# A change to a kernel

A Trainium2 kernel in raw Bass. Each change is traced through the code before it is run; then its result is given, and at the end why.

## The inputs

From the reference program:

~~~python
D_MODEL = 1024
BATCH = 1
SEQ = 256
DEPTH = 2
CHUNK = 64
N_MIXERS = 2
MLSTM_HEADS = 4
MLSTM_DK = 128
MLSTM_DV = 256
CONV_W = 4
POOL_WINDOWS = (2, 4, 8, 16)
POOL_GROUPS = 4
POOL_GW = D_MODEL // POOL_GROUPS
MEM_LEN = 256
XATTN_HEADS = 4
XATTN_HD = D_MODEL // XATTN_HEADS
D_FF = 4 * D_MODEL
N_A = (DEPTH + 1) // 2
N_B = DEPTH // 2
ALPHA = (2 * DEPTH) ** 0.25
BETA = (8 * DEPTH) ** -0.25
LN_EPS = 1e-5
DEPTH_2 = 1
N_DIFF_HEADS = 4
DIFF_HEAD_DIM = 64
DIFF_WIDTH = N_DIFF_HEADS * 2 * DIFF_HEAD_DIM
N_MLA_HEADS = 4
MLA_NOPE_DIM = 128
MLA_ROPE_DIM = 64
MLA_QK_DIM = MLA_NOPE_DIM + MLA_ROPE_DIM
MLA_V_DIM = 128
MLA_Q_RANK = 384
MLA_KV_RANK = 256
MLA_WIDTH = N_MLA_HEADS * MLA_V_DIM
MIX_WIDTH = DIFF_WIDTH + MLA_WIDTH
IN_WIDTH = 3 * DIFF_WIDTH + MLA_Q_RANK + MLA_KV_RANK + MLA_ROPE_DIM
IN_SPLITS = [DIFF_WIDTH, 2 * DIFF_WIDTH, 3 * DIFF_WIDTH,
             3 * DIFF_WIDTH + MLA_Q_RANK, 3 * DIFF_WIDTH + MLA_Q_RANK + MLA_KV_RANK]
N_MOD = 6
EPS = 1e-6
def setup_inputs(seed=0):
    out = dict(first_inputs(seed))
    for name, value in second_inputs(seed + 1).items():
        if name != "x":
            out[name + "_2"] = value
    return out
def setup_inputs(seed=0):
    import zlib
    import numpy as np
    out = dict(_drawn_inputs(seed))
    spreads = {}
    factors = {'mlstm_norm_g': 8.0,
     'pool_scale': 8.0,
     'mlp_b1': 6.071,
     'mlp_b2': 3.276,
     'lambda_q1_2': 3.104,
     'g_q_lat_2': 4.933}
    for name, (base, spread) in spreads.items():
        noise = np.random.default_rng([zlib.crc32(name.encode()), seed]).standard_normal(out[name].shape)
        drawn = base * np.exp(spread * noise) if base else spread * noise
        out[name] = __import__('jax').numpy.asarray(drawn.astype(out[name].dtype))
    for name, factor in factors.items():
        out[name] = (out[name] * factor).astype(out[name].dtype)
    return out
~~~

## The kernel

This version passes the check below. Parts that the changes do not touch are left out, as marked.

~~~python
import math
from contextlib import ExitStack
import numpy as np
import concourse.bass as bass
from concourse import mybir
F32 = mybir.dt.float32
F32R = mybir.dt.float32r
ACT = mybir.ActivationFunctionType
ALU = mybir.AluOpType
AX = mybir.AxisListType.X
ALPHA = 4 ** 0.25
LN_EPS = 1e-5
EPS = 1e-6
NEG = -1e30
NR = 4
NS = 4
CH = 2048
# ... lines 18 to 25 stand in the diff
        self.sem, self.at, self.n = sem, {}, 0
    def add(self, key):
        self.n += 1
        assert self.at.setdefault(key, self.n) == self.n, key
        return self.sem
    def __getitem__(self, key):
        assert key in self.at or not Count.known, key
        return self.sem, self.at.get(key, 1)
class Steps:
    def __init__(self, sem):
        self.sem, self.n = sem, 0
    def add(self):
        self.n += 1
        return self.sem
    def now(self):
        return self.sem, self.n
class Dry:
    def then_inc(self, sem, by=1):
        return self
# ... lines 45 to 50 left out
    def add(name, src, a, b):
        out.append((name, src, a, b))
# ... lines 53 to 56 left out
        for kh in range(2):
# ... lines 58 to 61 left out
        for kh in range(2):
# ... lines 63 to 108 left out
def qup_parts(w, raw):
    r = raw[:, 0:1152].rearrange("p (k h c) -> p k h c", k=3, h=2)
    o = w[:, 0:1536].rearrange("p (k c) -> p k c", k=3)
    part = lambda a: o[:, :, a:a + 128].rearrange("p k (h c) -> p k h c", h=2)
# ... lines 113 to 116 left out
def build_program(nc, I, out):
    ctx = ExitStack()
    with ctx:
        def sb(name, shape, dt=F32):
            return ctx.enter_context(nc.sbuf_tensor(name, shape, dt))
        def sem(name):
            return ctx.enter_context(nc.semaphore(name))
        counts = []
        def count(name):
            counts.append(Count(sem(name)))
            return counts[-1]
        RAW = [sb(f"raw{i}", [128, CH]) for i in range(NR)]
        WH = [sb(f"wh{i}", [128, CH], F32R) for i in range(NS)]
        WL = [sb(f"wl{i}", [128, CH], F32R) for i in range(NS)]
        X = sb("X", [128, 2, 1024])
        U = sb("U", [128, 2, 1024])
        S = sb("S", [128, 8, 256])
        XS = sb("XS", [128, 8, 512], F32R)
        XH, XL = XS[:, :, 0:256], XS[:, :, 256:512]
        KV = sb("KV", [128, 4096])
        FHT = sb("FHT", [128, 1280], F32R)
        FLT = sb("FLT", [128, 1280], F32R)
        AR = sb("AR", [128, 8800])
        FH = [FHT[:, 512 * i:512 * i + 512] for i in range(2)]
# ... lines 141 to 147 stand in the diff
        WB = [ctx.enter_context(nc.psum_tensor(f"WB{i}", [128, 512], F32)) for i in range(4)]
        sm_at = {}
        def cols(key, n):
            if key not in sm_at:
                a = max((b for _, b in sm_at.values()), default=0)
                sm_at[key] = (a, a + n)
                assert a + n <= 352
# ... lines 155 to 169 stand in the diff
        GH = FH[0][:, :].rearrange("p (k c) -> p k c", k=8)
        GL = FL[0][:, :].rearrange("p (k c) -> p k c", k=8)
        DT = [AR[:, 384 * n:384 * n + 384] for n in range(2)]
        SC = [AR[:, 768 + 384 * n:1152 + 384 * n] for n in range(2)]
        JK = AR[:, 1536:1792]
        UC = cols("uc", 72)
        MH = cols("mh", 2)
        CACT = cols("cact", 8)
# ... lines 178 to 185 left out
        WM = TMP[:, 1536:2624]
# ... lines 187 to 213 left out
        TR = BV[1][:, 256:384].rearrange("p (n t c) -> p n t c", n=2, t=2)
# ... lines 215 to 221 left out
        chunks = chunk_list(I)
        mms = [n for n, c in enumerate(chunks) if c[0][0] not in ("ada", "pool")]
        N = {c[0]: n for n, c in enumerate(chunks)}
        M = {chunks[n][0]: m for m, n in enumerate(mms)}
        s_raw = [sem(f"raw_in{i}") for i in range(NR)]
# ... lines 227 to 237 stand in the diff
            count("act_" + n) for n in "front mlstm y ln xa mlp pool mod mix ffn".split())
        dve_zero, dve_front, dve_mlstm, dve_y, dve_ln, dve_xa, dve_mlp, dve_mod, dve_mix, dve_ffn = (
            count("dve_" + n) for n in "zero front mlstm y ln xa mlp mod mix ffn".split())
        po_front, po_mlstm, po_ln, po_mod, po_mix = (
            count("po_" + n) for n in "front mlstm ln mod mix".split())
        act_own, dve_own, po_own = (sem(n + "_own") for n in ("act", "dve", "po"))
        def tensor(e):
            used, holder = [0], [None] * 4
            def bank(key):
                i = used[0] % 4
                used[0] += 1
                if holder[i] is not None:
                    e.wait_ge(*freed.get(holder[i], (dve_own, 1)))
                holder[i] = key
                bank_of[key] = WB[i]
                return WB[i]
            def fm(m, a, b, off, o, xh=XH, xl=XL, hi=None, lo=None):
                H, L = WH[m % NS], WL[m % NS]
                at = lambda k: slice(k * b + off, k * b + off + 128)
                e.wait_ge(*w_hi[m])
# ... lines 258 to 261 left out
                e.wait_ge(*w_lo[m])
# ... lines 263 to 269 left out
            def wide(m, key):
                H, L = WH[m % NS], WL[m % NS]
# ... lines 272 to 280 left out
            def tm(m, a, b, c0, c1, o, t, k0, start, stop, xh=XH, xl=XL, hi=None, lo=None, pick=None, amid=None):
                tk = slice(128 * t, 128 * t + 128)
                pick = pick or (lambda w, k: w[:, k * b + c0:k * b + c1])
                H, L = WH[m % NS], WL[m % NS]
# ... lines 285 to 320 left out
            def pair(s, names, cnt, free):
                ms = [M[n] for n in names]
                def part(n, t, w, x, ks, wait=None, start=False, stop=False):
                    for k in ks:
                        if wait:
                            wait(k)
                        f = e.matmul(YB[n][:, 256 * t:256 * t + 256], x[:, k, 128 * t:128 * t + 128],
                                     w[ms[n] % NS][:, 256 * k:256 * k + 256], start=start and k == 0,
                                     stop=stop and k == 7)
                    return f
                def first(n, t):
                    hi = ln_hi(s, t) if n == 0 else None
                    e.wait_ge(*w_hi[ms[n]])
                    part(n, t, WH, XH, range(4), hi, start=True)
                    e.wait_ge(*w_lo[ms[n]])
                    part(n, t, WL, XH, range(4))
                    part(n, t, WH, XH, range(4, 8), hi)
                    part(n, t, WL, XH, range(4, 8))
# ... lines 339 to 345 left out
                for n in range(2):
                    first(n, 1)
                    key = ("pair",) + names[n]
                    part(n, 1, WH, XL, range(8), ln_lo(s, 1) if n == 0 else None, stop=True).then_inc(cnt.add(key))
                    ends[ms[n]] = cnt[key]
            def turn_pair(key, src, ready, cnt):
                W = bank(key)
                e.wait_ge(*ready)
                for f in range(2):
                    for t in range(2):
                        p = e.transpose(W[:, 256 * f + 128 * t:256 * f + 128 * t + 128],
                                        src[:, 256 * t + 128 * f:256 * t + 128 * f + 128], IDN[:, :])
                p.then_inc(cnt.add(key))
            def turn(key, src, ks, cnt):
                W = bank(key)
# ... lines 361 to 393 stand in the diff
                        p = fm(m, 8, 256, 128 * f, W[:, 256 * f:256 * f + 256])
# ... lines 395 to 407 stand in the diff
                    e.wait_ge(*dve_front["gates"])
                    for k in range(8):
                        e.matmul(W[0:64, 0:256], GL[:, k, :], XH[:, k, :], start=False, stop=False)
                    for k in range(8):
                        p = e.matmul(W[0:64, 0:256], GH[:, k, :], XL[:, k, :], start=False, stop=k == 7)
                    p.then_inc(pe_front.add("gates"))
            def panel(name, j, cnt):
                Ws = [bank((name, j, t)) for t in range(2)]
                for kh in range(2):
                    m = M[name, j, kh]
                    for t in range(2):
                        p = tm(m, 4, 512, 0, 512, Ws[t][:, :], t, 4 * kh, kh == 0, kh == 1)
                        if kh == 1:
                            p.then_inc(cnt.add((name, j, t)))
                    if kh == 0:
                        p.then_inc(cnt.add((name, j, "half")))
                    ends[m] = cnt[(name, j, "half") if kh == 0 else (name, j, 1)]
            for j in range(4):
# ... lines 426 to 440 stand in the diff
            def mt_lo(k):
                if k % 2 == 0:
                    e.wait_ge(*dve_mlstm["mt", k // 2])
            def keys(j):
                m, W = M["mk", j], bank(("mk", j))
                for f in range(2):
                    p = fm(m, 8, 256, 128 * f, W[:, 256 * f:256 * f + 256],
                           hi=mt_hi if j == f == 0 else None, lo=mt_lo if j == f == 0 else None)
                p.then_inc(pe_mlstm.add(("mk", j)))
                ends[m] = pe_mlstm["mk", j]
            def head_a(h):
                W = bank(("mb", h))
                e.wait_ge(d_tab, 32)
                e.wait_ge(*dve_front["gm"])
# ... lines 455 to 457 left out
                e.wait_ge(*act_front["qc", 1])
# ... lines 459 to 461 left out
            def head_c(h):
                C = SC[h % 2]
                e.wait_ge(*dve_mlstm["sc", h])
                e.wait_ge(*act_front["vo", 1, 1])
# ... lines 466 to 510 left out
            def ln_hi(s, t, k0=0):
                def wait(k):
# ... lines 513 to 519 left out
            def ln_lo(s, t, k0=0):
                n = 4 if by_row(s) else 2
                def wait(k):
# ... lines 523 to 544 left out
                def turned(h):
                    W = bank(("xt", i, h))
                    P = halves(PB[h % 2])
                    e.wait_ge(*dve_xa["p", i, h])
                    for m in range(2):
                        for t in range(2):
                            p = e.transpose(W[:, 256 * m + 128 * t:256 * m + 128 * t + 128],
                                            P[:, t, 128 * m:128 * m + 128], IDN[:, :])
                    p.then_inc(pe_xa.add(("t", i, h)))
# ... lines 554 to 803 left out
            def xo(b):
                if b < 2:
                    hi = lambda t, k: e.wait_ge(*act_mix["xd", b])
                    lo = lambda t, k: e.wait_ge(*dve_mix["xd", b])
                else:
                    hi = lambda t, k: e.wait_ge(*act_mix["mo", 2 * b - 4 + k])
                    lo = lambda t, k: e.wait_ge(*dve_mix["mo", 2 * b - 4 + k])
# ... lines 811 to 833 left out
            def down(js):
                def free(t, nb):
                    return dve_mix["gated", 1, nb] if t else dve_ffn["u", 0] if nb else act_ffn["g", 0]
                rows("down", js[0], [("down", n) for n in js],
                     [(halves(FH[n % 2]), halves(FL[n % 2]), 0, lambda t, k, n=n: e.wait_ge(*act_ffn["h", n]),
# ... lines 839 to 851 left out
        def scalar(e):
            at, steps_ = [0], Steps(act_own)
            def hi_to(m):
                while at[0] < len(mms) and at[0] <= m:
                    k = at[0]
                    at[0] += 1
                    n = mms[k]
                    name, _, a, b = chunks[n]
                    raw, w = RAW[n % NR], WH[k % NS]
                    e.wait_ge(*landed(n))
                    if k >= NS:
                        e.wait_ge(*ends.get(k - NS, (act_own, 1)))
                    if name[0] == "qup":
                        for o, s in qup_parts(w, raw):
                            f = e.copy(o, s)
                    else:
                        f = e.copy(w[:, 0:a * b], raw[:, 0:a * b])
# ... lines 869 to 919 stand in the diff
                for t in range(2):
                    W = bank_of.get(("vo", j, t), WB[0])
                    e.wait_ge(*pe_front["vo", j, t])
# ... lines 923 to 926 left out
                    f.then_inc(act_front.add(("vo", j, t)))
                    freed["vo", j, t] = act_front["vo", j, t]
                if j == 0 or j == 2:
# ... lines 930 to 947 stand in the diff
                W = bank_of.get(("mk", j), WB[0])
                e.wait_ge(*pe_mlstm["mk", j])
                e.copy(KT[:, 2 * j:2 * j + 2, :], halves(W[:, :])).then_inc(act_mlstm.add(("mk", j)))
                freed["mk", j] = act_mlstm["mk", j]
            def head_a(h):
                D = DT[h % 2]
                if h == 0:
                    e.wait_ge(*dve_front["uc"])
# ... lines 956 to 965 left out
            def mem_values(j):
                hi_to(M["mv", j, 1] + 3)
                for t in range(2):
                    W = bank_of.get(("mv", j, t), WB[0])
                    e.wait_ge(*pe_mlstm["mv", j, t])
                    e.copy(VM[:, t, 512 * j:512 * j + 512], W[:, :]).then_inc(act_mlstm.add(("mv", j, t)))
# ... lines 972 to 983 left out
            def y_blocks(q):
                for t in range(2):
                    W = bank_of.get(("y", t, q), WB[0])
                    e.wait_ge(*pe_turn["y", t, q])
                    for n in range(4):
                        k = 4 * q + n
                        f = e.activation((XH[:, k] if q else YH[:, k])[:, 128 * t:128 * t + 128],
                                         W[:, 128 * n:128 * n + 128], ACT.Identity,
                                         scale=PC[:, C_NG + k:C_NG + k + 1])
# ... lines 993 to 1000 left out
            def norm(s, g, b, between, amid=None):
                for t in range(2):
                    tk = slice(128 * t, 128 * t + 128)
                    for q in range(4):
# ... lines 1005 to 1008 left out
                        for n, k in enumerate((2 * q, 2 * q + 1)):
                            f = e.activation(S[:, k, tk], W[:, 128 * n:128 * n + 128], ACT.Identity,
                                             bias=b(k), scale=g(k))
# ... lines 1012 to 1020 left out
            def ln(i, j, m):
# ... lines 1022 to 1030 left out
            def part(key, o, ready, cnt, done):
                e.wait_ge(*ready)
                for f in range(2):
                    p = e.copy(o[:, 256 * f:256 * f + 256], bank_of.get(key + (f,), WB[0])[:, 256:512])
                p.then_inc(cnt.add(done))
# ... lines 1036 to 1060 left out
                def turned(h):
                    W = bank_of.get(("xt", i, h), WB[0])
                    e.wait_ge(*pe_xa["t", i, h])
                    if h > 0:
                        e.wait_ge(*pe_xa["v", i, h - 1])
                    e.copy(PT, W[:, :]).then_inc(act_xa.add(("pt", i, h)))
                    freed["xt", i, h] = act_xa["pt", i, h]
# ... lines 1068 to 1322 left out
            for t in range(2):
# ... lines 1324 to 1326 left out
                cs = slice(512, 1024)
                e.wait_ge(*dve_ffn["out", t, 1])
                e.dma_start(out[0, 128 * t:128 * t + 128, cs], U[:, t, cs]).then_inc(d_out1, 16)
        def vector(e):
            at, steps_ = [0, 0], Steps(dve_own)
            def step(f):
                f.then_inc(steps_.add())
                e.wait_ge(*steps_.now())
            def lo_to(m):
                while at[0] < len(chunks) and at[1] <= m:
# ... lines 1337 to 1340 left out
                    if name[0] == "ada":
                        _, k, c = name
                        acc = MOD[:, 2048 * c:2048 * c + 2048]
                        e.wait_ge(*landed(n))
                        if k == 0 and c == 0:
                            e.wait_ge(*act_front["cact"])
                            e.wait_ge(d_mod, 16)
                        if k > 0:
                            e.wait_ge(*w_ada[N["ada", k - 1, c]])
                        e.scalar_tensor_tensor(acc, raw[:, :], CACT[:, k:k + 1], acc, ALU.mult, ALU.add
                                               ).then_inc(w_ada.add(n))
# ... lines 1352 to 1356 left out
                    H, L = WH[m_ % NS], WL[m_ % NS]
                    e.wait_ge(*w_hi[m_])
# ... lines 1359 to 1363 left out
                    f.then_inc(w_lo.add(m_))
            e.memset(GH.bitcast(F32), 0.0)
            e.memset(GL.bitcast(F32), 0.0).then_inc(dve_zero.add("gates"))
# ... lines 1367 to 1398 stand in the diff
                    step(e.tensor_scalar(QC[:, k, :], QP[:, k, 0:256], cw(0), None, ALU.mult))
                    for n in range(1, 4):
                        p = e.scalar_tensor_tensor(QC[:, k, :], QP[:, k, n:n + 256], cw(n), QC[:, k, :],
                                                   ALU.mult, ALU.add)
# ... lines 1403 to 1425 stand in the diff
            step(e.tensor_tensor_scan(G[1], G[3], G[2], 0.0, ALU.mult, ALU.add))
            e.wait_ge(*dve_zero["gt"])
            step(e.tensor_tensor(GT[0:4, :], G[0], G[1], ALU.subtract))
            e.tensor_tensor_scan(G[4], GT[0:4, :], GT[0:4, :], 0.0, ALU.max, ALU.max
# ... lines 1430 to 1438 stand in the diff
                    W = bank_of.get("uv", WB[0])
                    e.wait_ge(*pe_front["uv"])
                    e.tensor_copy(UC.rearrange("p (t c) -> p t c", t=2),
                                  W[:, 0:128].rearrange("p (t c) -> p t c", t=2)[:, :, 0:36]
                                  ).then_inc(dve_front.add("uc"))
# ... lines 1444 to 1456 stand in the diff
                    e.tensor_tensor(XL[:, 2 * q:2 * q + 2, :], S[:, 2 * q:2 * q + 2, :],
                                    XH[:, 2 * q:2 * q + 2, :].bitcast(F32), ALU.subtract
                                    ).then_inc(dve_mlstm.add(("mt", q)))
            def decays(h):
# ... lines 1461 to 1463 left out
                if h == 0:
                    e.wait_ge(d_tab, 32)
                    e.wait_ge(*act_front["qc", 1])
# ... lines 1467 to 1482 left out
            def head_c(h):
                for t in range(2):
                    Y, w = YB[(2 * h + t) % 4], cols(("hc", h, t), 4)
                    em = UC[:, 36 * t + 32 + h:36 * t + 33 + h]
# ... lines 1487 to 1526 left out
            def y_blocks(q):
                for t in range(2):
                    tk = slice(128 * t, 128 * t + 128)
                    W = bank_of.get(("y", t, q), WB[0])
                    e.wait_ge(*act_y["y", t, q])
                    for n in range(4):
                        k = 4 * q + n
                        H, L = (XH, XL) if q else (YH, YL)
# ... lines 1535 to 1544 left out
            def evac(s, t, q, g, b):
                tk = slice(128 * t, 128 * t + 128)
# ... lines 1547 to 1553 left out
                e.tensor_copy(XH[:, 2 * q:2 * q + 2, tk], S[:, 2 * q:2 * q + 2, tk]).then_inc(dve_ln.add(("hi", s, t, q)))
            def rms_low(s, t, q):
                tk = slice(128 * t, 128 * t + 128)
# ... lines 1557 to 1618 left out
                def first(self):
                    self.centre(0, 0)
                    self.centre(0, 1)
                    self.scale(0, 0)
                    self.scale(0, 1)
                def second(self):
                    self.head(1, 0)
                    self.head(1, 1)
                    self.centre(1, 0)
                    self.low(0, 0)
                    self.scale(1, 0)
                    self.low(0, 1)
                    self.centre(1, 1)
                    self.scale(1, 1)
                    self.low(1, 0)
                    self.low(1, 1)
# ... lines 1635 to 1738 left out
                e.tensor_copy(MC[:, :], bank_of.get("mod", WB[0])[:, 0:64].rearrange("p (n a) -> p n a", a=2)[:, :, 0]
                              ).then_inc(dve_mod.add("mcc"))
# ... lines 1741 to 1906 left out
            def gated(rows, cnt, n, t, h):
                cs = slice(512 * h, 512 * h + 512)
# ... lines 1909 to 1947 left out
            for t in range(2):
# ... lines 1949 to 1952 left out
                for h in range(2):
                    cs = slice(512 * h, 512 * h + 512)
                    e.scalar_tensor_tensor(U[:, t, cs], X[:, t, cs], cols(("rms", "out", t), 4)[:, 3:4], BV[gi][:, cs],
                                           ALU.mult, ALU.mult).then_inc(dve_ffn.add(("out", t, h)))
        def gpsimd(e):
            steps_, loads, users = Steps(po_own), [0], [None, None]
            def step(f):
                f.then_inc(steps_.add())
                e.wait_ge(*steps_.now())
            def bvec(name, src):
# ... lines 1963 to 1966 left out
                e.dma_start(BV[n][:, :], src.partition_broadcast(128)).then_inc(d_bv[n], 16)
                bv_of[name] = n, (d_bv[n], 16 * (loads[0] // 2 + (loads[0] % 2 if n == 0 else 0)))
                return bv_of[name]
# ... lines 1970 to 1996 stand in the diff
                    w = cols(("hc", h, t), 4)
                    e.wait_ge(*act_mlstm["sq", h, t])
                    step(e.tensor_scalar(w[:, 2:3], w[:, 2:3], 1 / 256, LN_EPS, ALU.mult, ALU.add))
# ... lines 2000 to 2022 left out
            e.dma_start(MOD[0:1, :], I["b_ada_2"][0].rearrange("(a c) -> a c", a=1)).then_inc(d_mod, 16)
            layer_norm(0, 0)
            layer_norm(0, 1)
            e.dma_start(WM, I["c_win"]).then_inc(d_wm, 16)
# ... lines 2027 to 2063 left out
        def sync(e):
            def load(n):
                if n >= NR:
                    before = chunks[n - NR][0]
                    e.wait_ge(*(w_ada[n - NR] if before[0] == "ada" else
                                pe_rows["pool", 1, 1] if before[0] == "pool" else w_lo[M[before]]))
                c = 0
                for src in parts(n):
                    size = math.prod(src.shape[1:])
                    dst = RAW[n % NR][:, c:c + size]
                    if len(src.shape) == 3:
# ... lines 2075 to 2087 stand in the diff
                    for dst, src in ((BV[0][:, :], I["c_alibi"]), (BV[1][:, 0:256], I["c_causal"]),
                                     (BV[1][:, 256:384], I["c_rope_t"]), (AR[:, 8192:8704], I["c_rope_f"])):
                        e.dma_start(dst, src).then_inc(d_tb, 16)
                    for k, x in enumerate(("q1", "q2", "k1", "k2")):
                        e.dma_start(LB[:, k, :], I[f"lambda_{x}_2"][0].partition_broadcast(128)).then_inc(d_lam, 16)
                load(n)
            for t in range(2):
                e.wait_ge(*dve_ffn["out", t, 0])
                e.dma_start(out[0, 128 * t:128 * t + 128, 0:512], U[:, t, 0:512]).then_inc(d_out0, 16)
            e.wait_ge(d_out0, 32)
            e.wait_ge(d_out1, 32)
# ... lines 2099 to 2104 left out
        Count.known = True
        block = ctx.enter_context(nc.Block())
        block.sync(sync)
        block.gpsimd(gpsimd)
# ... lines 2109 to 2114 stand in the diff
    c = {"c_idn": np.eye(128, dtype=f)}
    sel = np.zeros((4, 4, 128), f)
    for h in range(4):
        sel[h, h] = 1.0
    c["c_sel"] = sel.reshape(4, 512)
    c["c_msk"] = np.concatenate([np.where(p[None, :] >= p[:, None], 0.0, NEG), np.zeros((128, 128))], 1).astype(f)
    win = np.zeros((4, 256, 256), f)
    t = np.arange(256)
    for g, w in enumerate((2, 4, 8, 16)):
        inside = (t[None, :] >= t[:, None]) & (t[None, :] - t[:, None] < w)
        win[g] = inside / np.minimum(t + 1, w).astype(f)[None, :]
        win[g] -= np.eye(256, dtype=f)
    c["c_win"] = np.concatenate([np.concatenate([win[g, 0:128, 0:144], win[g, 128:256, 128:256]], 1)
                                 for g in range(4)], 1).astype(f)
    rel = (128 + p[:, None] - t[None, :]).astype(f)
    slopes = 2.0 ** (-8.0 * np.arange(1, 5, dtype=f) / 4)
    c["c_alibi"] = np.concatenate([np.where(rel >= 0, -s * rel, NEG) for s in slopes], 1).astype(f)
    c["c_causal"] = np.where(rel >= 0, 0.0, NEG).astype(f)
    inv = (f(10000.0) ** (-np.arange(0, 64, 2, dtype=f) / f(64))).astype(f)
    ang = (np.arange(256, dtype=f)[:, None] * inv[None, :]).astype(f)
    cos, sin = np.cos(ang).astype(f), np.sin(ang).astype(f)
# ... lines 2136 to 2152 stand in the diff
    build_program(nc, args, out)
    r = run_bass_kernel_spmd(nc, [arrays], core_ids=[0])
    return r.results[0]["out_0"]
~~~

## The check

Each version is built for the chip and then run in the instruction-level simulator with its race detector on. The run must end, and the outputs must be finite and agree with the reference within bounds. A version can fail by a data race, a semaphore race, a deadlock, NaN or inf, wrong values, a read of memory that it has not written, or a refusal by the build. The simulator fills memory that was never written with NaN and refuses most reads of bytes that still belong to an earlier tile. The race detector takes semaphore waits and drains, with what follows from them, as order. Queue order serves between TensorE's matmuls and transposes, except in the row-tile case below; on another engine it does not order a compute instruction's write after an earlier compute instruction's read, whatever the distance. It also counts as data races, when nothing orders them, two engines on one PSUM bank and 32-partition quadrant, reads included; two matmuls from different row tiles of one tiling mode into one bank and quadrant; and two Pool instructions in which different Q7 cores both read or both write the same 16 partitions, the cores being counted from each operand's start partition. A wait on an engine's compute instruction covers its earlier compute instructions. Most reads of SBUF or PSUM bytes last written under another tensor's name are refused, padding included.

## Change 1, to the kernel above

~~~diff
--- before.py
+++ after.py
@@ -18,8 +18,7 @@
 LAMBDA_INIT = 0.8 - 0.6 * math.exp(0.0)
 MIXER = ("k0 k2 y0 l0 v0 n0 a0 k1 z0 a1 b0 v1 q0 u0 c0 b1 e0 e1 c1 d0 k3 f0 d1 a2 g0 x0 q1 f1 r0 a3 b2 e2 "
          "c2 g1 b3 e3 f2 d2 c3 r1 f3 d3 g2 x1 g3").split()
-C_LNG, C_LNB, C_B1, C_NG, C_C = 32, 80, 128, 192, 200
-C_GM, C_GF, C_GQ, C_GK, C_GD = 256, 264, 272, 275, 277
+C_B1, C_NG, C_C, C_GM, C_GF, C_GQ, C_GK, C_GD, C_WG, C_GB = 32, 96, 104, 112, 120, 128, 131, 133, 134, 198
 class Count:
     known = False
     def __init__(self, sem):
@@ -141,7 +140,7 @@
         FL = [FLT[:, 512 * i:512 * i + 512] for i in range(2)]
         BV = [sb(f"bv{i}", [128, 1024]) for i in range(2)]
         IDN = sb("IDN", [128, 128])
-        PC = sb("PC", [128, 278])
+        PC = sb("PC", [128, 200])
         SM = sb("SM", [128, 352])
         BN = sb("BN", [128, 2, 16])
         YB = [ctx.enter_context(nc.psum_tensor(f"YB{i}", [128, 512], F32)) for i in range(4)]
@@ -155,15 +154,14 @@
             a, b = sm_at[key]
             return SM[:, a:b]
         halves = lambda w: w.rearrange("p (f c) -> p f c", f=2)
-        GRAW = BV[1][:, 768:832].rearrange("p (k c) -> p k c", k=8)
-        gb = cols("gb", 2)
+        GRAW = PC[:, C_WG:C_WG + 64].rearrange("p (k c) -> p k c", k=8)
+        gb = PC[:, C_GB:C_GB + 2]
         QP = AR[:, 0:8 * 260].rearrange("p (k c) -> p k c", k=8)
         QC = AR[:, 2080:2080 + 2048].rearrange("p (k c) -> p k c", k=8)
         V1 = AR[:, 4128:4128 + 2064].rearrange("p (t h c) -> p t h c", t=2, h=4)
         OG = AR[:, 6192:6192 + 2048].rearrange("p (t c) -> p t c", t=2)
         GT = AR[:, 8240:8240 + 256]
         MSK = AR[:, 8544:8800]
-        ROWS = QC.rearrange("p k c -> p (k c)")[:, 0:384].rearrange("p (r c) -> p r c", r=3)
         G = [BV[0][0:4, 256 * n:256 * n + 256] for n in range(4)] + [BV[1][0:4, 0:256]]
         CSEL = BV[1][0:4, 256:768]
         YH, YL = (w[:, 0:1024].rearrange("p (k c) -> p k c", k=4) for w in (FHT, FLT))
@@ -227,11 +225,13 @@
         parts = lambda n: chunks[n][1] if isinstance(chunks[n][1], list) else [chunks[n][1]]
         landed = lambda n: (s_raw[n % NR], 16 * sum(len(parts(i)) for i in range(n % NR, n + 1, NR)))
         ends, freed, bank_of, bv_of = {}, {}, {}, {}
-        d_idn, d_half, d_rows, d_gates, d_tab, d_mem, d_mod, d_wm, d_tb, d_lam, d_out0, d_out1 = (
-            sem("in_" + n) for n in "idn half rows gates tab mem mod wm tb lam out0 out1".split())
+        d_idn, d_cols, d_tab, d_mem, d_mod, d_wm, d_tb, d_lam, d_out0, d_out1 = (
+            sem("in_" + n) for n in "idn cols tab mem mod wm tb lam out0 out1".split())
+        d_xt = [sem(f"in_xt{q}") for q in range(4)]
+        d_first = [sem(f"in_first{q}") for q in range(3)] + [s_raw[0]]
         d_x = [sem(f"in_x{t}") for t in range(2)]
         d_bv = [sem(f"in_bv{n}") for n in range(2)]
-        w_hi, w_lo, w_half, w_ada, w_pool = (count(n) for n in "w_hi w_lo w_half w_ada w_pool".split())
+        w_hi, w_lo, w_hi0, w_lo0, w_ada, w_pool = (count(n) for n in "w_hi w_lo w_hi0 w_lo0 w_ada w_pool".split())
         pe_turn, pe_front, pe_mlstm, pe_rows, pe_xa, pe_mlp, pe_pool, pe_mod, pe_mix, pe_ffn = (
             count("pe_" + n) for n in "turn front mlstm rows xa mlp pool mod mix ffn".split())
         act_front, act_mlstm, act_y, act_ln, act_xa, act_mlp, act_pool, act_mod, act_mix, act_ffn = (
@@ -361,33 +361,37 @@
                 for n, k in enumerate(ks):
                     f = e.transpose(W[:, 128 * n:128 * n + 128], src(k), IDN[:, :])
                 f.then_inc(cnt.add(key))
-            e.wait_ge(d_idn, 16)
-            for t in range(2):
-                e.wait_ge(d_x[t], 16)
-                for q in range(2):
-                    turn(("x", t, q), lambda k: X[:, t, 128 * k:128 * k + 128], range(4 * q, 4 * q + 4), pe_turn)
+            def blocks(Ws, m, w, x, ks, start=False, stop=False):
+                for f in range(2):
+                    for k in ks:
+                        p = e.matmul(Ws[f], w[m % NS][:, 256 * k + 128 * f:256 * k + 128 * f + 128], x[:, k, :],
+                                     start=start and k == 0, stop=stop and k == 7)
+                return p
             def first():
-                Ws = [bank(("in", 0, f))[:, 0:256] for f in range(2)]
-                def part(w, x, kh, start=False, stop=False):
-                    for f in range(2):
-                        for k in range(4 * kh, 4 * kh + 4):
-                            p = e.matmul(Ws[f], w[0][:, 256 * k + 128 * f:256 * k + 128 * f + 128], x[:, k, :],
-                                         start=start and k == 0, stop=stop and k == 7)
-                    return p
-                for kh in range(2):
-                    e.wait_ge(*act_front["x", 1, kh])
-                    e.wait_ge(*(w_half["hi"] if kh == 0 else w_hi[0]))
-                    part(WH, XH, kh, start=True)
-                    e.wait_ge(*(w_half["lo"] if kh == 0 else w_lo[0]))
-                    part(WL, XH, kh)
-                for kh in range(2):
-                    e.wait_ge(*dve_front["x", 1, kh])
-                    p = part(WH, XL, kh, stop=True)
-                return p
+                Ws = [YB[f][:, 0:256] for f in range(2)]
+                for q in range(4):
+                    ks = range(2 * q, 2 * q + 2)
+                    e.wait_ge(*act_front["x", q])
+                    e.wait_ge(*(w_hi0[q] if q < 3 else w_hi[0]))
+                    blocks(Ws, 0, WH, XH, ks, start=True)
+                    e.wait_ge(*(w_lo0[q] if q < 3 else w_lo[0]))
+                    blocks(Ws, 0, WL, XH, ks)
+                    if q > 0:
+                        e.wait_ge(*dve_front["x", q - 1])
+                        blocks(Ws, 0, WH, XL, range(2 * q - 2, 2 * q))
+                e.wait_ge(*dve_front["x", 3])
+                return blocks(Ws, 0, WH, XL, range(6, 8), stop=True)
+            def second():
+                m, Ws = M["in", 1], [bank(("in", 1, f))[:, 0:256] for f in range(2)]
+                e.wait_ge(*w_hi[m])
+                blocks(Ws, m, WH, XH, range(8), start=True)
+                blocks(Ws, m, WH, XL, range(8))
+                e.wait_ge(*w_lo[m])
+                return blocks(Ws, m, WL, XH, range(8), stop=True)
             for j in range(4):
                 m = M["in", j]
-                if j == 0:
-                    p = first()
+                if j < 2:
+                    p = (first, second)[j]()
                 else:
                     W = bank(("in", j))
                     for f in range(2):
@@ -395,13 +399,7 @@
                 p.then_inc(pe_front.add(("in", j)))
                 ends[m] = pe_front["in", j]
                 if j == 0:
-                    W = bank("cols")
-                    e.wait_ge(d_rows, 16 * 11)
-                    for r in range(3):
-                        p = e.transpose(W[:, 128 * r:128 * r + 128], ROWS[:, r, :], IDN[:, :])
-                    p.then_inc(pe_front.add("cols"))
-                if j == 1:
-                    W = bank("gates")
+                    W = YB[2]
                     e.wait_ge(*act_front["gates"])
                     for k in range(8):
                         e.matmul(W[0:64, 0:256], GH[:, k, :], XH[:, k, :], start=k == 0, stop=False)
@@ -426,15 +424,11 @@
                 panel("vo", j, pe_front)
                 if j == 0:
                     W = bank("uv")
+                    e.wait_ge(d_idn, 16)
                     e.wait_ge(*act_front["em"])
                     for t in range(2):
                         p = e.transpose(W[:, 64 * t:64 * t + 64], GT[0:64, 128 * t:128 * t + 128], IDN[0:64, 0:64])
                     p.then_inc(pe_front.add("uv"))
-                if j == 1 or j == 2:
-                    e.wait_ge(d_mem, 16)
-                    for q in range(2):
-                        turn(("mem", j - 1, q), lambda k: U[:, j - 1, 128 * k:128 * k + 128],
-                             range(4 * q, 4 * q + 4), pe_turn)
             def mt_hi(k):
                 if k % 2 == 0:
                     e.wait_ge(*act_mlstm["mt", k // 2])
@@ -869,51 +863,46 @@
                     f.then_inc(w_hi.add(k))
             def wait_own():
                 e.wait_ge(*steps_.now())
-            def blocks(key, q, t, n, cnt, wait, H=XH, L=XL):
-                e.wait_ge(*wait)
-                w = bank_of.get(key, WB[0])[:, 0:128 * n].rearrange("p (k c) -> p k c", k=n)
-                e.copy(H[:, 4 * q:4 * q + n, 128 * t:128 * t + 128], w).then_inc(cnt.add(key))
-            for t in range(2):
-                for q in range(2):
-                    blocks(("x", t, q), q, t, 4, act_front, pe_turn["x", t, q])
+            def projected(j):
+                e.wait_ge(*pe_front["in", j])
+                if j > 1:
+                    e.copy(QP[:, 2 * j:2 * j + 2, 3:259], halves(bank_of.get(("in", j), WB[0])[:, :])
+                           ).then_inc(act_front.add(("qp", j)))
+                    freed["in", j] = act_front["qp", j]
+                else:
+                    for f in range(2):
+                        W = bank_of.get(("in", 1, f), WB[0]) if j else YB[f]
+                        p = e.copy(QP[:, 2 * j + f, 3:259], W[:, 0:256])
+                    p.then_inc(act_front.add(("qp", j)))
+                    for f in range(2):
+                        freed["in", j, f] = act_front["qp", j]
+            for q in range(4):
+                ks, cs = slice(2 * q, 2 * q + 2), slice(512 * q, 512 * q + 512)
+                e.wait_ge(d_xt[q], 16)
+                e.copy(XH[:, ks, :], S[:, ks, :]).then_inc(act_front.add(("x", q)))
+                e.wait_ge(d_first[q], 16)
+                e.copy(WH[0][:, cs], RAW[0][:, cs]).then_inc(w_hi0.add(q) if q < 3 else w_hi.add(0))
             at[0] = 1
-            e.wait_ge(*landed(0))
-            e.copy(WH[0][:, 1024:2048], RAW[0][:, 1024:2048]).then_inc(w_hi.add(0))
-            hi_to(M["in", 1])
-            e.wait_ge(d_gates, 48)
+            e.wait_ge(d_cols, 16)
             e.wait_ge(*dve_zero["gates"])
             e.copy(GH[:, :, 0:4], GRAW[:, :, 0:4])
             e.copy(GH[:, :, 32:36], GRAW[:, :, 4:8]).then_inc(act_front.add("gates"))
+            hi_to(M["in", 1])
+            projected(0)
             hi_to(M["in", 3])
-            for j in range(4):
-                if j == 2:
-                    e.wait_ge(*dve_front["abs"])
-                    e.activation(G[3], G[2], ACT.Exp, scale=-1.0).then_inc(steps_.add())
-                    wait_own()
-                    e.activation(G[4], G[3], ACT.Ln, bias=1.0).then_inc(act_front.add("ln"))
-                    hi_to(M["vo", 0, 1])
-                if j == 3:
-                    e.wait_ge(*dve_front["bM"])
-                    e.activation(GT[32:36, :], G[2], ACT.Exp, scale=-1.0).then_inc(act_front.add("em"))
-                    e.activation(CACT, PC[:, C_C:C_C + 8], ACT.Silu).then_inc(act_front.add("cact"))
-                e.wait_ge(*pe_front["in", j])
-                if j == 0:
-                    for f in range(2):
-                        p = e.copy(QP[:, f, 3:259], bank_of.get(("in", 0, f), WB[0])[:, 0:256])
-                    p.then_inc(act_front.add(("qp", 0)))
-                    for f in range(2):
-                        freed["in", 0, f] = act_front["qp", 0]
-                    W = bank_of.get("cols", WB[0])
-                    e.wait_ge(*pe_front["cols"])
-                    e.copy(PC[:, :], W[:, 0:278]).then_inc(act_front.add("pc"))
-                    freed["cols"] = act_front["pc"]
-                else:
-                    W = bank_of.get(("in", j), WB[0])
-                    e.copy(QP[:, 2 * j:2 * j + 2, 3:259], halves(W[:, :])).then_inc(act_front.add(("qp", j)))
-                    freed["in", j] = act_front["qp", j]
-                if j == 0:
-                    hi_to(M["vo", 0, 0])
-            hi_to(M["in", 3] + 3)
+            e.wait_ge(*dve_front["abs"])
+            e.activation(G[3], G[2], ACT.Exp, scale=-1.0).then_inc(steps_.add())
+            wait_own()
+            e.activation(G[4], G[3], ACT.Ln, bias=1.0).then_inc(act_front.add("ln"))
+            projected(1)
+            hi_to(M["vo", 0, 0])
+            e.wait_ge(*dve_front["bM"])
+            e.activation(GT[32:36, :], G[2], ACT.Exp, scale=-1.0).then_inc(act_front.add("em"))
+            e.activation(CACT, PC[:, C_C:C_C + 8], ACT.Silu).then_inc(act_front.add("cact"))
+            hi_to(M["vo", 0, 1])
+            projected(2)
+            hi_to(M["vo", 1, 0])
+            projected(3)
             e.wait_ge(*dve_zero["v1"])
             for j in range(4):
                 hi_to(M["vo", j, 1] + 3)
@@ -930,18 +919,9 @@
                     e.wait_ge(*dve_front["conv", j // 2 * 2 + 1])
                     e.activation(QC[:, 2 * j:2 * j + 4, :], QC[:, 2 * j:2 * j + 4, :], ACT.Silu
                                  ).then_inc(act_front.add(("qc", j // 2)))
-                if j == 1 or j == 2:
-                    t = j - 1
-                    e.wait_ge(*pe_turn["mem", t, 0])
-                    W = bank_of.get(("mem", t, 0), WB[0])
-                    e.copy(S[:, 0:4, 128 * t:128 * t + 128], W[:, :].rearrange("p (k c) -> p k c", k=4)
-                           ).then_inc(act_front.add(("mem", t)))
-                    freed["mem", t, 0] = act_front["mem", t]
             e.wait_ge(*pe_front["vo", 3, 1])
-            e.wait_ge(*act_front["mem", 1])
+            e.wait_ge(d_mem, 16)
             for q in range(4):
-                if q == 2:
-                    e.wait_ge(*dve_front["mem", 1])
                 e.copy(XH[:, 2 * q:2 * q + 2, :], S[:, 2 * q:2 * q + 2, :]).then_inc(act_mlstm.add(("mt", q)))
             def keys(j):
                 hi_to(M["mk", j] + 3)
@@ -1367,32 +1347,19 @@
             e.memset(QP[:, :, 0:3], 0.0).then_inc(dve_zero.add("qp"))
             e.memset(V1[:, :, :, 256:258], 1.0).then_inc(dve_zero.add("v1"))
             e.memset(GT[0:64, :], 0.0).then_inc(dve_zero.add("gt"))
-            def x_low(t, q):
-                W = bank_of.get(("x", t, q), WB[0])
-                tk = slice(128 * t, 128 * t + 128)
-                e.wait_ge(*act_front["x", t, q])
-                e.tensor_tensor(XL[:, 4 * q:4 * q + 4, tk], W[:, :].rearrange("p (k c) -> p k c", k=4),
-                                XH[:, 4 * q:4 * q + 4, tk].bitcast(F32), ALU.subtract
-                                ).then_inc(dve_front.add(("x", t, q)))
-                freed["x", t, q] = dve_front["x", t, q]
-            x_low(0, 0)
-            x_low(0, 1)
-            e.wait_ge(d_half, 16)
-            e.tensor_copy(WH[0][:, 0:1024], RAW[0][:, 0:1024]).then_inc(w_half.add("hi"))
-            e.wait_ge(*w_half["hi"])
-            e.tensor_tensor(WL[0][:, 0:1024], RAW[0][:, 0:1024], WH[0][:, 0:1024].bitcast(F32), ALU.subtract
-                            ).then_inc(w_half.add("lo"))
-            x_low(1, 0)
+            for q in range(4):
+                ks, cs = slice(2 * q, 2 * q + 2), slice(512 * q, 512 * q + 512)
+                e.wait_ge(*(w_hi0[q] if q < 3 else w_hi[0]))
+                e.tensor_tensor(WL[0][:, cs], RAW[0][:, cs], WH[0][:, cs].bitcast(F32), ALU.subtract
+                                ).then_inc(w_lo0.add(q) if q < 3 else w_lo.add(0))
+                e.wait_ge(*act_front["x", q])
+                e.tensor_tensor(XL[:, ks, :], S[:, ks, :], XH[:, ks, :].bitcast(F32), ALU.subtract
+                                ).then_inc(dve_front.add(("x", q)))
             at[:] = [1, 1]
-            e.wait_ge(*w_hi[0])
-            e.tensor_tensor(WL[0][:, 1024:2048], RAW[0][:, 1024:2048], WH[0][:, 1024:2048].bitcast(F32), ALU.subtract
-                            ).then_inc(w_lo.add(0))
-            x_low(1, 1)
             def conv(j):
                 e.wait_ge(*act_front["qp", j])
                 e.wait_ge(*dve_zero["qp"])
-                if j == 0:
-                    e.wait_ge(*act_front["pc"])
+                e.wait_ge(d_cols, 16)
                 for f in range(2):
                     k = 2 * j + f
                     cw = lambda n: PC[:, 8 * n + k:8 * n + k + 1]
@@ -1403,23 +1370,20 @@
                         if n < 3:
                             step(p)
                     p.then_inc(dve_front.add(("conv", j) if f else ("conv0", j)))
-            lo_to(M["in", 1])
             e.wait_ge(*act_front["gates"])
             for o, c in ((0, 0), (32, 4)):
                 p = e.tensor_tensor(GL[:, :, o:o + 4], GRAW[:, :, c:c + 4], GH[:, :, o:o + 4].bitcast(F32),
                                     ALU.subtract)
             p.then_inc(dve_front.add("gates"))
-            lo_to(M["in", 3])
-            conv(0)
-            W = bank_of.get("gates", WB[0])
+            lo_to(M["in", 1])
             e.wait_ge(*pe_front["gates"])
-            e.tensor_scalar(G[0], W[0:4, 0:256], gb[0:4, 0:1], None, ALU.add)
-            e.tensor_copy(G[1], W[32:36, 0:256]).then_inc(dve_front.add("g1"))
-            freed["gates"] = dve_front["g1"]
-            e.wait_ge(*dve_front["g1"])
+            e.tensor_scalar(G[0], YB[2][0:4, 0:256], gb[0:4, 0:1], None, ALU.add)
+            step(e.tensor_copy(G[1], YB[2][32:36, 0:256]))
             step(e.tensor_scalar(G[1], G[1], gb[0:4, 1:2], None, ALU.add))
             e.scalar_tensor_tensor(G[2], G[1], -1.0, G[1], ALU.mult, ALU.max).then_inc(dve_front.add("abs"))
-            lo_to(M["vo", 0, 0])
+            lo_to(M["in", 2])
+            conv(0)
+            lo_to(M["in", 3])
             e.wait_ge(*act_front["ln"])
             e.scalar_tensor_tensor(G[2], G[1], 0.0, G[4], ALU.min, ALU.subtract)
             step(e.memset(G[3], 1.0))
@@ -1430,9 +1394,9 @@
                                  ).then_inc(dve_front.add("gm"))
             e.wait_ge(*dve_front["gm"])
             e.tensor_tensor(G[2], G[1], G[4], ALU.add).then_inc(dve_front.add("bM"))
-            lo_to(M["vo", 0, 1])
+            lo_to(M["vo", 0, 0])
             conv(1)
-            lo_to(M["in", 3] + 3)
+            lo_to(M["vo", 1, 0])
             for j in range(4):
                 lo_to(M["vo", j, 1] + 3)
                 if j == 0:
@@ -1444,13 +1408,6 @@
                     freed["uv"] = dve_front["uc"]
                 if j < 2:
                     conv(2 + j)
-                if j == 1 or j == 2:
-                    t = j - 1
-                    e.wait_ge(*pe_turn["mem", t, 1])
-                    W = bank_of.get(("mem", t, 1), WB[0])
-                    e.tensor_copy(S[:, 4:8, 128 * t:128 * t + 128], W[:, :].rearrange("p (k c) -> p k c", k=4)
-                                  ).then_inc(dve_front.add(("mem", t)))
-                    freed["mem", t, 1] = dve_front["mem", t]
             def mem_lows():
                 for q in range(4):
                     e.wait_ge(*act_mlstm["mt", q])
@@ -1970,27 +1927,12 @@
             def rsqrt(o, x, sem_):
                 e.tensor_tensor(o, x, MH[:, 0:o.shape[1]], ALU.pow).then_inc(sem_)
             e.memset(MH, -0.5).then_inc(po_front.add("mh"))
-            e.memset(ROWS[:, 1:3, :], 0.0).then_inc(po_front.add("rows"))
-            vec = lambda v: v.rearrange("(k c) -> k c", c=128)
-            mat = lambda v: v.rearrange("i (k c) -> (i k) c", c=128)
-            lnr = lambda v: v.rearrange("i j (k c) -> (i j k) c", c=128)
-            e.dma_start(GRAW, I["mlstm_w_in"][0][:, 3072:3080].rearrange("(k p) c -> p k c", p=128)
-                        ).then_inc(d_gates, 16)
-            e.wait_ge(*po_front["rows"])
-            for dst, src in ((ROWS[0:32, 0, :], mat(I["mlstm_conv_w"][0])), (ROWS[32:80, 0, :], lnr(I["ln_g"])),
-                             (ROWS[80:128, 0, :], lnr(I["ln_b"])), (ROWS[0:64, 1, :], mat(I["mlp_b1"])),
-                             (ROWS[64:72, 1, :], vec(I["mlstm_norm_g"][0])), (ROWS[72:80, 1, :], vec(I["c_2"][0])),
-                             (ROWS[0:8, 2, :], vec(I["g_mix_2"][0])), (ROWS[8:16, 2, :], vec(I["g_ffn_2"][0])),
-                             (ROWS[16:19, 2, :], vec(I["g_q_lat_2"][0])), (ROWS[19:21, 2, :], vec(I["g_kv_lat_2"][0])),
-                             (ROWS[21:22, 2, :], vec(I["g_diff_out_2"][0]))):
-                e.dma_start(dst, src).then_inc(d_rows, 16)
-            for n in range(2):
-                e.dma_start(gb[0:4, n:n + 1], I["mlstm_gate_b"][0, 4 * n:4 * n + 4].rearrange("(p a) -> p a", a=1)
-                            ).then_inc(d_gates, 16)
+            e.wait_ge(*act_front["x", 3])
+            e.wait_ge(*dve_front["x", 3])
             e.dma_start(CSEL, I["c_sel"]).then_inc(d_tab, 16)
             e.dma_start(MSK[:, :], I["c_msk"]).then_inc(d_tab, 16)
-            e.wait_ge(*pe_front["in", 0])
-            e.dma_start(U[:, :, :], I["mem"][0].rearrange("(t p) c -> p t c", p=128)).then_inc(d_mem, 16)
+            e.wait_ge(*pe_front["in", 3])
+            e.dma_start(S[:, :, :], I["mem_t"]).then_inc(d_mem, 16)
             e.wait_ge(*po_front["mh"])
             for h in range(4):
                 for t in range(2):
@@ -2075,13 +2017,18 @@
                         dst = dst.rearrange("p (a b) -> p a b", a=src.shape[1])
                     e.dma_start(dst, src).then_inc(s_raw[n % NR], 16)
                     c += size
-            e.dma_start(IDN[:, :], I["c_idn"]).then_inc(d_idn, 16)
-            for t in range(2):
-                e.dma_start(X[:, t, :], I["x"][0, 128 * t:128 * t + 128, :]).then_inc(d_x[t], 16)
-            for kh, done in enumerate((d_half, s_raw[0])):
-                dst = RAW[0][:, 1024 * kh:1024 * kh + 1024].rearrange("p (a b) -> p a b", a=4)
-                e.dma_start(dst, chunks[0][1][:, 4 * kh:4 * kh + 4, :]).then_inc(done, 16)
+            for q in range(4):
+                ks, dst = slice(2 * q, 2 * q + 2), RAW[0][:, 512 * q:512 * q + 512]
+                e.dma_start(S[:, ks, :], I["x_t"][:, ks, :]).then_inc(d_xt[q], 16)
+                e.dma_start(dst.rearrange("p (a b) -> p a b", a=2), chunks[0][1][:, ks, :]).then_inc(d_first[q], 16)
+                if q == 2:
+                    e.dma_start(PC[:, :], I["cols"]).then_inc(d_cols, 16)
             for n in range(1, len(chunks)):
+                if n == 4:
+                    e.dma_start(IDN[:, :], I["c_idn"]).then_inc(d_idn, 16)
+                if n == 8:
+                    for t in range(2):
+                        e.dma_start(X[:, t, :], I["x"][0, 128 * t:128 * t + 128, :]).then_inc(d_x[t], 16)
                 if n == N["dv", 1]:
                     e.wait_ge(*pe_mod["g", 1, 1])
                     e.wait_ge(*dve_ln["x", "12", 1, 1])
@@ -2109,6 +2056,16 @@
         block.scalar(scalar)
         block.vector(vector)
         block.tensor(tensor)
+def laid_out(I):
+    turned = lambda a: a.reshape(256, 8, 128).transpose(2, 1, 0)
+    vec = lambda a: a.reshape(-1, 128).T
+    gate_b = np.zeros((128, 2), np.float32)
+    gate_b[0:4] = I["mlstm_gate_b"][0].reshape(2, 4).T
+    gates = I["mlstm_w_in"][0][:, 3072:3080].reshape(8, 128, 8).transpose(1, 0, 2).reshape(128, 64)
+    names = ["mlp_b1", "mlstm_norm_g", "c_2", "g_mix_2", "g_ffn_2", "g_q_lat_2", "g_kv_lat_2", "g_diff_out_2"]
+    columns = [vec(I["mlstm_conv_w"][0])] + [vec(I[n]) for n in names] + [gates, gate_b]
+    out = {"x_t": turned(I["x"][0]), "mem_t": turned(I["mem"][0]), "cols": np.concatenate(columns, 1)}
+    return {k: np.ascontiguousarray(v) for k, v in out.items()}
 def constants():
     f = np.float32
     p = np.arange(128)
@@ -2136,17 +2093,17 @@
     c["c_rope_t"] = np.concatenate([x[128 * t:128 * t + 128] for x in (cos, sin) for t in range(2)], 1)
     c["c_rope_f"] = np.concatenate([np.tile(cos.T, (4, 1)), np.tile(np.concatenate([-sin.T, sin.T]), (2, 1))], 1)
     return {k: np.ascontiguousarray(v, dtype=f) for k, v in c.items()}
-_INS = ["x", "mem", "mlstm_w_in", "mlstm_gate_b", "mlstm_conv_w", "mlstm_norm_g", "mlstm_w_out", "pool_w",
-        "pool_scale", "mem_w_kv", "xattn_wq", "xattn_wo", "mlp_w1", "mlp_b1", "mlp_w2", "mlp_b2", "ln_g", "ln_b",
-        "c_2", "w_ada_2", "b_ada_2", "g_mix_2", "w_in_2", "lambda_q1_2", "lambda_k1_2", "lambda_q2_2",
-        "lambda_k2_2", "g_diff_out_2", "g_q_lat_2", "w_q_up_2", "g_kv_lat_2", "w_kv_up_2", "w_out_2", "g_ffn_2",
-        "w_ffn_gate_2", "w_ffn_up_2", "w_ffn_down_2", "g_final_2"]
+_INS = ["x", "mlstm_w_in", "mlstm_w_out", "pool_w", "pool_scale", "mem_w_kv", "xattn_wq", "xattn_wo", "mlp_w1",
+        "mlp_w2", "mlp_b2", "ln_g", "ln_b", "w_ada_2", "b_ada_2", "w_in_2", "lambda_q1_2", "lambda_k1_2",
+        "lambda_q2_2", "lambda_k2_2", "w_q_up_2", "w_kv_up_2", "w_out_2", "w_ffn_gate_2", "w_ffn_up_2",
+        "w_ffn_down_2", "g_final_2"]
 def kernel(**inputs):
     import concourse.bacc as bacc
     from concourse.bass_utils import run_bass_kernel_spmd
     nc = bacc.Bacc("TRN2", target_bir_lowering=False, num_devices=1)
     arrays, args = {}, {}
-    for name, a in [(n, np.ascontiguousarray(inputs[n])) for n in _INS] + list(constants().items()):
+    laid = {n: np.ascontiguousarray(inputs[n]) for n in _INS} | laid_out(inputs)
+    for name, a in list(laid.items()) + list(constants().items()):
         arrays[f"in_{name}"] = a
         args[name] = nc.dram_tensor(f"in_{name}", a.shape, mybir.dt.from_np(a.dtype), kind="ExternalInput").ap()
     out = nc.dram_tensor("out_0", (1, 256, 1024), F32, kind="ExternalOutput").ap()
~~~

### Trace

1. Hunks in order.
- The constants drop `C_LNG` and `C_LNB` and add `C_WG` and `C_GB`. `PC` becomes 200 wide. `GRAW` and `gb` become views of `PC`. `ROWS` goes.
- The semaphores are now `d_cols`, `d_xt[4]` and `d_first[4]` (the last is `s_raw[0]`), plus counts `w_hi0` and `w_lo0`.
- Tensor: the transposes of x, of the columns and of mem go. `first` uses YB[0] and YB[1], the gates use YB[2], and `second` uses two WB banks.
- Scalar, vector, Pool and sync queues are reordered. x arrives transposed in `S`, and mem arrives later in `S`.
- Host: `laid_out` is added and `_INS` is shortened.

2. Do the column offsets match the host's order?
- The widths are conv 4*8=32, b1 64, norm_g 8, c_2 8, g_mix 8, g_ffn 8, q_lat 3, kv_lat 2, diff 1, gates 64, gate_b 2.
- The running starts are 0, 32, 96, 104, 112, 120, 128, 131, 133, 134, 198, and the end is 200. All equal the constants.
- `conv` reads `PC[:, 8 * n + k]`, and `reshape(-1, 128).T` puts row n, block k in that column.
- The gates go (8,128,8), then (128,8,8), then 64, matching `(k c)` with k=8. `gate_b[0:4]` is `(2,4).T`, so column 0 holds the first four and column 1 the other four.
- `turned` gives (128,8,256), the shape of `S`. The values agree.

3. Could a hidden line still name `C_LNG`? `norm` takes `g(k)` and `b(k)`, but its callers' lines are left out. No printed line other than the removed definition uses the name. This stays open as a risk and is not a finding.

4. Semaphore counts at the start.
- Chunk 0's last quarter raises `s_raw[0]` to 16, and `landed(0)` is 16 for its one part. Chunk 4 then waits for higher multiples.
- `load(4)` waits on `w_lo[0]`, which is added at q=3 of the vector loop after `w_hi[0]`. RAW[0] is therefore no longer being read. No two DMAs share `s_raw[0]` in flight here.
- `w_hi.add(0)` is the first addition, and `at[0] = 1` makes `hi_to` start at 1. The vector's `at[:] = [1, 1]` does the same.

5. The first matmuls, trip by trip.
- q=0: wait `act_front["x",0]` and `w_hi0[0]`, then WH·XH on k=0,1 with start at k=0 in each of YB[0] and YB[1]. Then `w_lo0[0]` and WL·XH.
- q=2: the same for k=4,5, then `dve_front["x",1]` and WH·XL on k=2,3.
- q=3: `w_hi[0]`, `w_lo[0]`, then k=4,5, then `dve_front["x",3]` and k=6,7 with stop at 7.
- All three products cover k=0..7. One start per bank clears the bits once, as the Trainium skill's "PSUM — Partial Sum Buffer" asks. `second` has the same coverage in two separate banks.

6. Gates.
- ACT waits on `d_cols` and `dve_zero["gates"]` before writing GH. The vector reads GRAW after `act_front["gates"]`, which carries `d_cols`.
- GL is overwritten after its own memset. The order runs memset, `dve_zero`, ACT, `act_front["gates"]`, vector. It closes.
- G[0] and G[1] read YB[2] after `pe_front["gates"]`, and `step` waits for completion before G[1] is read. `gb` is at partitions 0:4, like the output.

7. Are the YB banks reused safely by the mLSTM heads?
- PE `head_a` waits on `dve_front["gm"]`, which comes after both reads of YB[2], and on `act_front["qc", 1]`, which comes after `projected(0)` read YB[0] and YB[1].
- During in,1 to in,3 PE writes only WB. No bank has two engines.

8. WB rotation.
- in,1 takes WB0 and WB1, in,2 takes WB2, in,3 takes WB3. vo,0 takes WB0 and WB1 after `freed["in",1,f]`, uv takes WB2 after `freed["in",2]`, and vo,1,0 takes WB3 after `freed["in",3]`.
- `projected(1)` sets the freed keys for both f. The unused keys for j=0 do no harm.

9. Is there a cycle?
- ACT: gates, hi(in1), `projected(0)` waiting for pe in,0, hi(in3), `abs`, `ln`, `projected(1)`, hi(vo00), `bM`, hi(vo01), `projected(2)`, hi(vo10), `projected(3)`.
- Vector: GL, lo(in1), pe gates, `abs`, lo(in2), conv(0), lo(in3), `ln`, `gm`, `bM`, lo(vo00), conv(1), lo(vo10).
- `abs` needs only PE gates. PE gates need in,0, and the GL it needs is issued earlier. lo(in2) needs the hi after `projected(0)`, which is reachable. conv(1) needs `projected(1)`, which needs pe in,1 with lo(in1) done.
- vo00 is m=4, since `M["in",3]+3` was vo10. It needs ends[0]. vo01 needs ends[1], and vo10 needs ends[2], which follows lo(in2). Each is earlier than its waiter.
- The next `hi_to(8)` needs the first half of panel vo 0, whose hi and lo are already issued. No cycle.

10. Is `S` rewritten too early? Pool waits on `act_front["x",3]` and `dve_front["x",3]`, the last readers of x in `S`, before `e.dma_start(S[:, :, :], I["mem_t"])`. ACT waits on `d_mem` and on `pe_front["vo",3,1]` before XH changes. The vector's lows wait on `act_mlstm["mt", q]`, which carries both. Closed for the printed users.

11. IDN loads before chunk 4, and PE waits `d_idn` before the `uv` transpose, its first use. MSK and CSEL follow with `d_tab`, which PE and the vector both await at 32. AR 8544:8800 and BV[1][0:4, 256:768] overlap nothing still in use. BV[1] columns 768 up no longer carry GRAW.

12. X now loads at n == 8, and the removed PE loop held the only printed `d_x` wait.
- Does the residual's reader wait for it? "DMA: Bandwidth & Descriptors" gives order by the completion semaphore.
- The first readers of X are in left-out lines. With a `d_x` wait there, it is ordered. `d_tab` is awaited again by each consuming engine, which suggests waits beside use. The printed text does not decide it.

13. Operands. `I["x_t"]` slices and `chunks[0][1]` slices are (128,2,256), matching the destinations. The identity, activation and scalar operands are legal. `PC` shrinks, so space falls.

14. Weighing. All the printed counts, banks, values and waits close. The riskiest new access is the DMA of mem into `S`, closed by Pool's waits on `act_front["x", 3]` and `dve_front["x", 3]`. The late X load is the main doubt and would appear as a data race; a leftover `C_LNG` is the lesser. The forecast leans to a pass.

Verdict before the run: it passes the check (chance of passing: 64 in 100).

### Result

The version passed the check. It also gave the right result on a Trainium2 chip.

## Why change 1 passed

A near version failed with a data race:

~~~text
RaceCondition: Single-core race (core 0)
READ(raw0) without proper synchronization with prior op WRITE(raw0) that updates in_first1 to 16, but this READ only waited on in_first1 >= 0. The prior op is SDMA packets on HWDGE queue of SP (qSPDynamicHW) engines 0,1,2,3,4,5,6,7,8,9,10,11,12,13,14,15 (#3 on engine 0).
Prior Instruction I-55 :  SP DMACopy out=[dt.float32@raw0_set+512:[[2048, 128], [256, 2], [1, 256]]] in=[dt.float32@in_mlstm_w_in_set+788480:[[3080, 128], [394240, 2], [1, 256]]] queue=qSPDynamicHW mode=Copy oob_is_err=True cce_op=AluOpType.bypass single_packet=False ant_dge_precooked=True  update:S[in_first1]+=16
[cut]
~~~

From that version to this one:

~~~diff
--- before.py
+++ after.py
@@ -232,5 +232,5 @@
         d_x = [sem(f"in_x{t}") for t in range(2)]
         d_bv = [sem(f"in_bv{n}") for n in range(2)]
-        w_hi, w_lo, w_first, w_ada, w_pool = (count(n) for n in "w_hi w_lo w_first w_ada w_pool".split())
+        w_hi, w_lo, w_hi0, w_lo0, w_ada, w_pool = (count(n) for n in "w_hi w_lo w_hi0 w_lo0 w_ada w_pool".split())
         pe_turn, pe_front, pe_mlstm, pe_rows, pe_xa, pe_mlp, pe_pool, pe_mod, pe_mix, pe_ffn = (
             count("pe_" + n) for n in "turn front mlstm rows xa mlp pool mod mix ffn".split())
@@ -373,7 +373,7 @@
                     ks = range(2 * q, 2 * q + 2)
                     e.wait_ge(*act_front["x", q])
-                    e.wait_ge(*(w_first["hi", q] if q < 3 else w_hi[0]))
+                    e.wait_ge(*(w_hi0[q] if q < 3 else w_hi[0]))
                     blocks(Ws, 0, WH, XH, ks, start=True)
-                    e.wait_ge(*(w_first["lo", q] if q < 3 else w_lo[0]))
+                    e.wait_ge(*(w_lo0[q] if q < 3 else w_lo[0]))
                     blocks(Ws, 0, WL, XH, ks)
                     if q > 0:
@@ -882,5 +882,5 @@
                 e.copy(XH[:, ks, :], S[:, ks, :]).then_inc(act_front.add(("x", q)))
                 e.wait_ge(d_first[q], 16)
-                e.copy(WH[0][:, cs], RAW[0][:, cs]).then_inc(w_first.add(("hi", q)) if q < 3 else w_hi.add(0))
+                e.copy(WH[0][:, cs], RAW[0][:, cs]).then_inc(w_hi0.add(q) if q < 3 else w_hi.add(0))
             at[0] = 1
             e.wait_ge(d_cols, 16)
@@ -1350,7 +1350,7 @@
             for q in range(4):
                 ks, cs = slice(2 * q, 2 * q + 2), slice(512 * q, 512 * q + 512)
-                e.wait_ge(*(w_first["hi", q] if q < 3 else w_hi[0]))
+                e.wait_ge(*(w_hi0[q] if q < 3 else w_hi[0]))
                 e.tensor_tensor(WL[0][:, cs], RAW[0][:, cs], WH[0][:, cs].bitcast(F32), ALU.subtract
-                                ).then_inc(w_first.add(("lo", q)) if q < 3 else w_lo.add(0))
+                                ).then_inc(w_lo0.add(q) if q < 3 else w_lo.add(0))
                 e.wait_ge(*act_front["x", q])
                 e.tensor_tensor(XL[:, ks, :], S[:, ks, :], XH[:, ks, :].bitcast(F32), ALU.subtract
~~~

The place most easily broken is the hand-over of chunk 0 by quarters. For quarters 0 to 2 the vector engine never waits on `d_first[q]`; it reads `RAW[0][:, cs]` after `e.wait_ge(*(w_hi0[q] if q < 3 else w_hi[0]))`. That is sound because only ScalarE raises `w_hi0`, each time by the copy that follows `e.wait_ge(d_first[q], 16)`. Value q+1 can mean only that copy q is done. `w_lo0` is likewise raised only by the vector engine.

The near version put both engines' increments on one `w_first`. A `Count` gives each key one number in the order in which the code adds it, and the chip's semaphore does not see keys. If the ScalarE keys are numbered first (that order is left out), ("hi", 1) is 2, which ("hi", 0) plus the vector's own ("lo", 0) also reach. The vector engine could then read quarter 1 with nothing ordering it after the DMA. The message fits: a read of `raw0` against I-55, which writes at +512 and updates `in_first1`, with only `in_first1 >= 0` waited on. The reader is cut, but of the two printed readers of quarter 1 the ScalarE copy waits on `d_first[1]` itself, which leaves the vector `tensor_tensor`. The rule, from the code and the message, is that a threshold proves one event only if no other increments can reach it.

The trace in hindsight. Step 4 came nearest: it checked `s_raw[0]`, `w_hi[0]` and `w_lo[0]`. The gap is that `w_hi0` and `w_lo0`, named in step 1, were never traced to a single incrementing engine, though step 14 says "All the printed counts, banks, values and waits close". Recounted, the column offsets end at 134, 198 and 200, and `hi_to(8)` follows from 5 + 3. Steps 3 and 12 rested on left-out lines, and step 12's "suggests waits beside use" was a guess. Step 9 takes the chunk order from an unprinted list, and step 7 leans on heads mostly left out. The pass settles, for the check, the doubts over `C_LNG` and the late `X` load.

To carry over. When a load is split into pieces handed from ScalarE to VectorE by counted semaphores, check that each semaphore is raised by one engine only, or else that no wait value can be met by the other engine's increments, the waiter's own included.
